# A change to a kernel

A Trainium2 kernel in Tile. Each change is traced through the code before it is run; then its result is given, and at the end why.

## The inputs

From the reference program:

~~~python
D_MODEL = 2048
BATCH = 1
SEQ = 256
DEPTH = 2
CTX_LEN = 256
GRID_W = 64
CHUNK = 128
EPS = 1e-6
A_HEADS = 4
A_DIM = 128
A_WIDTH = A_HEADS * A_DIM
B_HEADS = 8
B_KV_HEADS = 2
HEAD_DIM = 128
B_GROUP = B_HEADS // B_KV_HEADS
B_WIDTH = B_HEADS * HEAD_DIM
B_KV_WIDTH = B_KV_HEADS * HEAD_DIM
WINDOW = 128
ROPE_THETA = 10000.0
ROPE_FREQS = HEAD_DIM // 4
C_GROUPS = 4
C_DIM = 128
C_WIDTH = C_GROUPS * C_DIM
MIX_WIDTH = A_WIDTH + B_WIDTH + C_WIDTH
SPLIT_SIZES = (A_WIDTH, A_WIDTH, A_WIDTH, B_WIDTH, B_KV_WIDTH, B_KV_WIDTH, B_WIDTH, C_WIDTH, C_WIDTH)
IN_COLS = 3 * A_WIDTH + 2 * B_WIDTH + 2 * B_KV_WIDTH + 2 * C_WIDTH
NEG_INF = -1e30
kernel_name = "hybrid_gmlp_swa_fnet_diffusion_trunk"
_drawn_inputs = setup_inputs
def setup_inputs(seed: int = 0) -> dict:
    key = jax.random.key(seed)
    ks = jax.random.split(key, 20)
    nrm = jax.random.normal
    f32 = jnp.float32
    return {
        "x": nrm(ks[0], (BATCH, SEQ, D_MODEL), f32),
        "c": nrm(ks[1], (BATCH, D_MODEL), f32),
        "ctx": nrm(ks[2], (BATCH, CTX_LEN, D_MODEL), f32),
        "c_ctx": nrm(ks[3], (D_MODEL,), f32),
        "w_mod": nrm(ks[4], (DEPTH, D_MODEL, 3 * D_MODEL), f32) * D_MODEL ** -0.5,
        "b_mod": nrm(ks[5], (DEPTH, 3 * D_MODEL), f32) * 0.01,
        "g_pre": 1.0 + 0.01 * nrm(ks[6], (DEPTH, D_MODEL), f32),
        "g_post": 1.0 + 0.01 * nrm(ks[7], (DEPTH, D_MODEL), f32),
        "w_in": nrm(ks[8], (DEPTH, D_MODEL, IN_COLS), f32) * D_MODEL ** -0.5,
        "w_out": nrm(ks[9], (DEPTH, MIX_WIDTH, D_MODEL), f32) * MIX_WIDTH ** -0.5,
        "g_sgu": 1.0 + 0.01 * nrm(ks[10], (DEPTH, A_WIDTH), f32),
        "w_sgu": nrm(ks[11], (DEPTH, A_HEADS, CHUNK, CHUNK), f32) * CHUNK ** -0.5,
        "b_sgu": nrm(ks[12], (DEPTH, A_HEADS, CHUNK), f32) * 0.01,
        "sink": nrm(ks[13], (DEPTH, B_HEADS), f32) * 0.5,
        "w_fourier": nrm(ks[14], (DEPTH, C_GROUPS, C_DIM, C_DIM), f32) * C_DIM ** -0.5,
        "b_fourier": nrm(ks[15], (DEPTH, C_GROUPS, C_DIM), f32) * 0.01,
    }
def setup_inputs(seed=0):
    import zlib
    import numpy as np
    out = dict(_drawn_inputs(seed))
    spreads = {}
    factors = {'b_mod': 3.051,
     'g_pre': 5.301,
     'g_post': 7.411,
     'g_sgu': 8.0,
     'b_sgu': 8.0,
     'sink': 8.0,
     'b_fourier': 8.0}
    for name, (base, spread) in spreads.items():
        noise = np.random.default_rng([zlib.crc32(name.encode()), seed]).standard_normal(out[name].shape)
        drawn = base * np.exp(spread * noise) if base else spread * noise
        out[name] = __import__('jax').numpy.asarray(drawn.astype(out[name].dtype))
    for name, factor in factors.items():
        out[name] = (out[name] * factor).astype(out[name].dtype)
    return out
~~~

## The kernel

This version passes the check below.

~~~python
from contextlib import ExitStack
import concourse.bass as bass
import concourse.tile as tile
from concourse import mybir
from concourse._compat import with_exitstack
F32 = mybir.dt.float32
F32R = mybir.dt.float32r
BF16 = mybir.dt.bfloat16
AF = mybir.ActivationFunctionType
ALU = mybir.AluOpType
P = 128
D = 2048
KT = D // P
S = 256
T = 2 * S
EPS = 1e-6
SCALE = 128 ** -0.5
NEG = -1e30
COL = dict(au=0, av=512, ag=1024, q=1536, k=2560, v=2816, bg=3072, cx=4096, cg=4608)
def units():
    u = []
    u += [("av", COL["av"], 512, 4 * i, 4) for i in range(4)]
    u += [("au01", COL["au"], 256, 8 * i, 8) for i in range(2)]
    u += [(f"au{h}", COL["au"] + 128 * h, 128, 0, 16) for h in (2, 3)]
    u += [(f"cx{h}", COL["cx"] + 128 * h, 128, 0, 16) for h in range(4)]
    u += [(f"ag{h}", COL["ag"] + 128 * h, 128, 0, 16) for h in range(4)]
    u += [(f"cg{h}", COL["cg"] + 128 * h, 128, 0, 16) for h in range(4)]
    u += [(f"k{h}", COL["k"] + 128 * h, 128, 0, 16) for h in range(2)]
    u += [("v", COL["v"], 256, 8 * i, 8) for i in range(2)]
    u += [(f"q{h}", COL["q"] + 128 * h, 128, 0, 16) for h in range(8)]
    u += [(f"bg{h}", COL["bg"] + 128 * h, 128, 0, 16) for h in range(8)]
    return u
UNITS = units()
UIDX = {}
for _i, _u in enumerate(UNITS):
    UIDX.setdefault(_u[0], []).append(_i)
CONST = [("ident", 128), ("sel", 2), ("cos", 256), ("sin", 256), ("m0", 128), ("m1", 128), ("cc", 128),
         ("sc", 128), ("ct", 512), ("nst", 512), ("selq", 512)]
COFF, _o = {}, 0
for _n, _w in CONST:
    COFF[_n] = (_o, _w)
    _o += _w
NCONST = _o
NFIRST = 130
VEC = [("bmod", 48), ("gpre", 16), ("gpost", 16), ("gsgu", 4), ("bf", 4)]
VOFF, _o = {}, 0
for _n, _w in VEC:
    VOFF[_n] = (_o, _w)
    _o += _w
NVEC = _o
@with_exitstack
def trunk_kernel(ctx: ExitStack, tc: tile.TileContext, xT, xhalf, cT, wss, wmod, win, wout, const, vec,
                 wmat, bs, sink, out):
    nc = tc.nc
    V, A, G, PE, DMA = nc.vector, nc.scalar, nc.gpsimd, nc.tensor, nc.sync
    pool = ctx.enter_context(tc.tile_pool(name="sb", bufs=1))
    psum = ctx.enter_context(tc.tile_pool(name="ps", bufs=1, space=bass.MemoryType.PSUM))
    cnt = [0]
    def sb(shape, dt, tag, bufs=1):
        cnt[0] += 1
        return pool.tile(shape, dt, tag=tag, bufs=bufs, name=f"{tag}_{cnt[0]}")
    def w2k(shape, dt=F32):
        return sb(shape, dt, "w2k", 8)
    def mm_ps(name="mm"):
        cnt[0] += 1
        return psum.tile([P, 512], F32, tag="mm", bufs=6, name=f"ps_{name}_{cnt[0]}")
    def ms_ps(name="ms"):
        cnt[0] += 1
        return psum.tile([P, 512], F32, tag="ms", bufs=2, name=f"ps_{name}_{cnt[0]}")
    ct = sb([P, KT, 2], F32, "ct")
    DMA.dma_start(ct, cT)
    vecs = sb([P, 2, NVEC], F32, "vecs")
    DMA.dma_start(vecs, vec)
    cst = sb([P, NCONST], F32, "cst")
    ones = sb([P, P], F32, "ones")
    V.memset(ones, 1.0)
    mhalf = sb([P, 4], F32, "mhalf")
    V.memset(mhalf, -0.5)
    zero4 = sb([P, 4], F32, "zero4")
    V.memset(zero4, 0.0)
    cs = sb([P, KT, 2], F32, "cs")
    A.activation(cs, ct, AF.Silu)
    cpad = sb([P, KT, 32], F32, "kt0")
    V.memset(cpad, 0.0)
    V.tensor_copy(cpad[:, :, 0:2], cs)
    class low:
        def __init__(self, n):
            self.n = n
        def __enter__(self):
            self.p = tc.cur_priority
            tc.cur_priority = self.p + self.n
        def __exit__(self, *a):
            tc.cur_priority = self.p
    def cc(name):
        o, w = COFF[name]
        return cst[:, o:o + w]
    def vc(l, name):
        o, w = VOFF[name]
        return vecs[:, l, o:o + w]
    ident = cc("ident")
    gs = [sb([P, KT, 2], F32, f"gs{l}") for l in range(2)]
    sh = [sb([P, KT, 2], F32, f"sh{l}") for l in range(2)]
    gg = [sb([P, KT, 2], F32, f"gg{l}") for l in range(2)]
    mraws = [0]
    def mod_cols(l, cb, ps8):
        what, j0 = cb // 4, (cb % 4) * 4
        b = vc(l, "bmod")[:, cb * 4:cb * 4 + 4].unsqueeze(2).to_broadcast([P, 4, 2])
        sl = slice(j0, j0 + 4)
        if what == 0:
            V.tensor_tensor(out=sh[l][:, sl], in0=ps8, in1=b, op=ALU.add)
        else:
            dst = (gs if what == 1 else gg)[l][:, sl]
            g = vc(l, "gpre" if what == 1 else "gpost")[:, sl].unsqueeze(2).to_broadcast([P, 4, 2])
            V.scalar_tensor_tensor(out=dst, in0=ps8, scalar=1.0 if what == 1 else 0.0, in1=b,
                                   op0=ALU.add, op1=ALU.add)
            V.tensor_tensor(out=dst, in0=dst, in1=g, op=ALU.mult)
    def mod_start(b):
        ps = ms_ps("mod")
        for kg in range(4):
            if b < 4:
                tags = [f"{t}{8 + 2 * kg + i}" for i in range(2) for t in ("hh", "hl")]
            elif kg % 3 == 2:
                tags = None
            else:
                tags = [f"yo{8 * (b % 2) * 0 + 4 * (kg % 3) + i}" for i in range(4)]
            if tags is None:
                ws = []
                for kk in range(0, 4, 2):
                    w = sb([P, 2, 512], F32, "mraw", 2)
                    DMA.dma_start(w, wss[b, kg][:, kk:kk + 2])
                    ws += [w[:, 0], w[:, 1]]
            else:
                ws = []
                for kk in range(4):
                    w = sb([P, 512], F32, tags[kk])
                    DMA.dma_start(w, wss[b, kg][:, kk])
                    ws.append(w)
            for kk in range(4):
                PE.matmul(ps[32 * kk:32 * kk + 32], cpad[:, kg * 4 + kk], ws[kk], start=kg == 0,
                          stop=kg == 3, tile_position=(0, 32 * kk))
            if kg < 3:
                yield
        r = w2k([P, 512])
        V.tensor_copy(r, ps)
        yield
        ps = ms_ps("modc")
        for j in range(4):
            PE.matmul(ps[:, 2 * j:2 * j + 2], r[:, j * P:(j + 1) * P], cc("sel"), start=True, stop=True)
        v = ps[:, 0:8].rearrange("p (j s) -> p j s", s=2)
        sl = slice(2 * b, 2 * b + 2)
        bm = vc(0, "bmod")
        def wide(c):
            return c.unsqueeze(2).to_broadcast([P, 2, 2])
        V.scalar_tensor_tensor(out=gs[0][:, sl], in0=v[:, 0:2], scalar=1.0, in1=wide(bm[:, 16 + 2 * b:18 + 2 * b]),
                               op0=ALU.add, op1=ALU.add)
        V.tensor_tensor(out=gs[0][:, sl], in0=gs[0][:, sl], in1=wide(vc(0, "gpre")[:, sl]), op=ALU.mult)
        V.tensor_tensor(out=sh[0][:, sl], in0=v[:, 2:4], in1=wide(bm[:, sl]), op=ALU.add)
    def mod_dve(l, cb, red):
        ns = 1 if (l == 1 and cb >= 8) else 2
        acc = None
        for kg in range(4):
            if acc is None:
                acc = sb([P, 2, 512], F32, "macc", 1)
            for kk in range(4):
                if kk % 2 == 0:
                    w = sb([P, 2, 512], F32, "mraw", 2)
                    DMA.dma_start(w, wmod[(cb - 8) if l == 0 else 4 + cb, kg][:, kk:kk + 2])
                for s in range(ns):
                    c = cs[:, kg * 4 + kk, s:s + 1]
                    if kg == 0 and kk == 0:
                        V.tensor_scalar(out=acc[:, s], in0=w[:, kk % 2], scalar1=c, scalar2=None, op0=ALU.mult)
                    else:
                        V.scalar_tensor_tensor(out=acc[:, s], in0=w[:, kk % 2], scalar=c, in1=acc[:, s],
                                               op0=ALU.mult, op1=ALU.add)
            if kg < 3:
                yield
        for s in range(ns):
            t = w2k([P, 512])
            V.transpose(t, acc[:, s])
            V.tensor_reduce(out=red[:, s], in_=t.rearrange("p (b j) -> p b j", j=32),
                            axis=mybir.AxisListType.X, op=ALU.add)
        if ns == 1:
            V.tensor_copy(red[:, 1], red[:, 0])
        yield
    def mod_four(l, cbs):
        red = sb([P, 4, 2, 16], F32, "red", 1)
        for i, cb in enumerate(cbs):
            yield from mod_dve(l, cb, red[:, i])
        later.add(mod_end(l, cbs, red), 45.0)
    def mod_end(l, cbs, red):
        ps = ms_ps("modc")
        for q in range(4):
            PE.matmul(ps[:, 0:32], cc("selq")[:, q * P:(q + 1) * P],
                      red.rearrange("p c s (j q) -> p c s j q", q=4)[:, :, :, :, q], start=q == 0, stop=q == 3)
        for i, cb in enumerate(cbs):
            mod_cols(l, cb, ps[:, 8 * i:8 * i + 8].rearrange("p (s j) -> p j s", s=2))
        yield 0.0
    def mod_rest():
        yield from mod_four(0, range(8, 12))
        yield from mod_four(1, range(4, 8))
        yield from mod_four(1, range(0, 4))
        yield from mod_four(1, range(8, 12))
    mods = mod_rest()
    LAG = 400
    YQ, YA, YB = [3.5, 5], [9.0, 7.0], [2.2, 3.2]
    def mod_step(n=1, lag=LAG):
        with low(lag):
            for _ in range(n):
                next(mods, None)
    class Later:
        def __init__(self):
            self.now, self.tasks = 0.0, []
        def add(self, gen, delay=0.0):
            self.tasks.append([self.now + delay, gen])
        def step(self, t):
            d = next(t[1], None)
            if d is None:
                self.tasks.remove(t)
            else:
                t[0] = max(t[0], self.now) + d
        def tick(self, dt):
            self.now += dt
            for t in list(self.tasks):
                if t[0] <= self.now:
                    self.step(t)
        def flush(self):
            while self.tasks:
                self.step(min(self.tasks, key=lambda t: t[0]))
    later = Later()
    class Stream:
        AHEAD = 3
        def __init__(self):
            self.src, self.out, self.pos, self.stop = [], [], 0, 0
            for l in range(2):
                def half(name, i, h):
                    return win[l, UIDX[name][i], h]
                for i in range(2):
                    self.src += [half("av", 2 * i, 0), half("au01", i, 0), half("av", 2 * i, 1),
                                 half("av", 2 * i + 1, 0), half("au01", i, 1), half("av", 2 * i + 1, 1)]
                for i, u in enumerate(UNITS):
                    if u[0] not in ("av", "au01"):
                        self.src += [win[l, i, 0], win[l, i, 1]]
                for j in range(KT):
                    self.src += [wout[l, j, 0], wout[l, j, 1]]
        def emit(self):
            r = sb([P, 1024], F32, "raw", 4)
            DMA.dma_start(r, self.src[len(self.out)])
            hi = sb([P, 1024], F32R, "whi", 4)
            A.copy(hi, r)
            lo = sb([P, 1024], F32R, "wlo", 4)
            V.tensor_tensor(out=lo, in0=r, in1=hi.bitcast(F32), op=ALU.subtract)
            self.out.append((hi, lo))
        def fetch(self):
            while len(self.out) < min(self.pos + 1 + self.AHEAD, self.stop or len(self.src)):
                self.emit()
        def next(self):
            self.fetch()
            self.pos += 1
            return self.out[self.pos - 1]
    W = Stream()
    def mm3(ps, st, mv, start, stop):
        PE.matmul(ps, st[0], mv[0], start=start, stop=False)
        PE.matmul(ps, st[0], mv[1], start=False, stop=False)
        PE.matmul(ps, st[1], mv[0], start=False, stop=stop)
    def part(w, c):
        return w[0][:, c], w[1][:, c]
    def rstd_cols(sums, n, dim):
        t = sb([P, 4], F32, "rs_a", 2)
        V.tensor_scalar(out=t[:, :n], in0=sums, scalar1=1.0 / dim, scalar2=EPS, op0=ALU.mult, op1=ALU.add)
        r = sb([P, 4], F32, "rs_b", 2)
        G.tensor_tensor(out=r[:, :n], in0=t[:, :n], in1=mhalf[:, :n], op=ALU.pow)
        return r
    def rstd_diag(sums, n, dim):
        r = rstd_cols(sums, n, dim)
        dg = w2k([P, n, P])
        for j in range(n):
            V.tensor_scalar(out=dg[:, j], in0=ident, scalar1=r[:, j:j + 1], scalar2=None, op0=ALU.mult)
        return dg
    def col_sums(ps, q, n, start=True, stop=True):
        if start:
            PE.matmul(ps[:, 0:n], ones, zero4[:, 0:n], start=True, stop=False)
        for j in range(n):
            PE.matmul(ps[:, j:j + 1], q[:, j * P:(j + 1) * P], ones[:, 0:1], start=False, stop=stop and j == n - 1)
    def bcast(dg, n):
        ps = ms_ps("rb")
        PE.matmul(ps[:, 0:n * P], ones, dg.rearrange("p a b -> p (a b)"), start=True, stop=True)
        return ps
    yo = [None] * KT
    hh = [None] * KT
    hl = [None] * KT
    def new_h(k):
        hh[k] = sb([P, T], F32R, f"hh{k}")
        hl[k] = sb([P, T], F32R, f"hl{k}")
    def make_h(l, k, rb, streams):
        t = w2k([P, T])
        for s in streams:
            sl = slice(s * S, (s + 1) * S)
            rsl = slice((s - streams[0]) * S, (s - streams[0] + 1) * S)
            V.scalar_tensor_tensor(out=t[:, sl], in0=yo[k][:, sl], scalar=gs[l][:, k, s:s + 1],
                                   in1=rb[:, rsl], op0=ALU.mult, op1=ALU.mult)
        for s in streams:
            sl = slice(s * S, (s + 1) * S)
            A.activation(hh[k][:, sl], t[:, sl], AF.Identity, bias=sh[l][:, k, s:s + 1])
        for s in streams:
            sl = slice(s * S, (s + 1) * S)
            V.scalar_tensor_tensor(out=hl[k][:, sl], in0=t[:, sl], scalar=sh[l][:, k, s:s + 1],
                                   in1=hh[k][:, sl].bitcast(F32), op0=ALU.add, op1=ALU.subtract)
    def add_sq(acc, src, sl, first):
        if first:
            A.activation(acc[:, sl], src, AF.Square)
        else:
            q = w2k([P, T])
            A.activation(q[:, sl], src, AF.Square)
            V.tensor_tensor(out=acc[:, sl], in0=acc[:, sl], in1=q[:, sl], op=ALU.add)
    FULL, LAT, CTX = slice(0, T), slice(0, S), slice(S, T)
    PASS = 0.648 / T
    def tunit(n, sl=None):
        sl = slice(0, n) if sl is None else sl
        ps = mm_ps("t")
        for k in range(KT):
            if k % 8 == 0:
                w = W.next()
            c = slice((k % 8) * P, (k % 8 + 1) * P)
            mm3(ps[:, sl], part(w, c), (hh[k][:, sl], hl[k][:, sl]), k == 0, k == KT - 1)
            later.tick(PASS * n)
        return ps
    def hold_unit(ws, sl):
        ps = mm_ps("t")
        for k in range(KT):
            c = slice((k % 8) * P, (k % 8 + 1) * P)
            mm3(ps[:, sl], part(ws[k // 8], c), (hh[k][:, sl], hl[k][:, sl]), k == 0, k == KT - 1)
            later.tick(PASS * (sl.stop - sl.start))
        return ps
    def layer(l):
        last = l == 1
        n = S if last else T
        nt = n // P
        ysl = (lambda k: yo[k][:, S:T]) if last else (lambda k: yo[k])
        y1 = {}
        if last:
            a = sb([P, 4, 256], F32, "vv")
            c = [sb([P, 2, S], F32, f"kt{j}") for j in range(2)]
            for j in range(4):
                y1[j], y1[12 + j] = a[:, j], c[j // 2][:, j % 2]
        ytmp = (lambda k: y1.get(k)) if last else ysl
        av = [mm_ps("av") for _ in range(nt)]
        au = [mm_ps("au") for _ in range(2)]
        def start_av(k, ts):
            c = slice((k % 2) * 512, (k % 2 + 1) * 512)
            for t in ts:
                sl = slice(t * P, (t + 1) * P)
                mm3(av[t], (hh[k][:, sl], hl[k][:, sl]), part(avw, c), k == 0, k == KT - 1)
        def start_au(k):
            for j in range(2):
                c = slice((k % 4) * 256 + j * P, (k % 4) * 256 + (j + 1) * P)
                mm3(au[j][:, 0:n], part(auw, c), (hh[k][:, 0:n], hl[k][:, 0:n]), k == 0, k == KT - 1)
            later.tick(PASS * 512 * nt + PASS * n * 2)
        for b in range(KT // 2):
            mod = mod_start(b + 1) if l == 0 and b < 7 else iter(())
            def step():
                next(mod, None)
            k = 2 * b
            prep_h(l, k)
            prep_h(l, k + 1)
            avw = W.next()
            if k % 4 == 0:
                auw = W.next()
            step()
            step()
            start_av(k, range(nt))
            start_au(k)
            step()
            step()
            start_av(k + 1, range(nt // 2))
            step()
            start_av(k + 1, range(nt // 2, nt))
            start_au(k + 1)
        if l == 0:
            for k in range(KT):
                yo[k] = sb([P, T], F32, f"yo{k}")
            DMA.dma_start(cst[:, NFIRST:], const[:, NFIRST:])
        ws = sb([P, 4, P], F32, "ws")
        DMA.dma_start(ws, wmat[l, 0])
        wf = w2k([P, 4, P])
        DMA.dma_start(wf, wmat[l, 1])
        bsb = sb([P, 4, P], F32, "bsb")
        DMA.dma_start(bsb, bs[l][None].to_broadcast([P, 4, P]))
        skb = sb([P, 8], F32, "skb")
        DMA.dma_start(skb, sink[l][None].to_broadcast([P, 8]))
        nskb = sb([P, 8], F32, "nskb")
        V.tensor_scalar(out=nskb, in0=skb, scalar1=-1.0, scalar2=None, op0=ALU.mult)
        def branch_a():
            vt = [w2k([P, 512]) for _ in range(nt)]
            ss = sb([P, 4], F32, "ss")
            for t in range(nt):
                A.activation(vt[t], av[t], AF.Gelu_apprx_tanh)
            for t in range(nt):
                A.activation(av[t], vt[t], AF.Square, accum_out=ss[:, t:t + 1])
            for j in range(2):
                A.activation(ytmp(j), au[j][:, 0:n], AF.Gelu_apprx_tanh)
            r = rstd_cols(ss[:, 0:nt], nt, 512)
            for t in range(nt):
                V.tensor_scalar(out=vt[t], in0=vt[t], scalar1=r[:, t:t + 1], scalar2=None, op0=ALU.mult)
            yield 12.0 if l == 0 else 7.0
            for h in range(4):
                ps = ms_ps("mix")
                for t in range(nt):
                    PE.matmul(ps[:, t * P:(t + 1) * P], vt[t][:, h * P:(h + 1) * P], ws[:, h], start=True, stop=True)
                m = w2k([P, nt, P])
                V.scalar_tensor_tensor(out=m, in0=ps[:, 0:n].rearrange("p (t q) -> p t q", q=P),
                                       scalar=vc(l, "gsgu")[:, h:h + 1],
                                       in1=bsb[:, h].unsqueeze(1).to_broadcast([P, nt, P]),
                                       op0=ALU.mult, op1=ALU.add)
                V.tensor_tensor(out=ytmp(h), in0=ytmp(h), in1=m.rearrange("p t q -> p (t q)"), op=ALU.mult)
                yield (12.0 if h == 1 else 2.0) if l == 0 else (7.0 if h == 1 else 2.0)
        mg = sb([P, 4, 2, P], F32, "mg")
        def fourier_mats():
            for j, nm in enumerate(("cc", "sc")):
                ps = ms_ps("mg")
                PE.matmul(ps, cc(nm), wf.rearrange("p g d -> p (g d)"), start=True, stop=True)
                V.tensor_copy(mg[:, :, j], ps.rearrange("p (g d) -> p g d", d=P))
            yield 0.0
        ctm = cc("ct").rearrange("p (j t) -> p j t", t=S)
        nstm = cc("nst").rearrange("p (j t) -> p j t", t=S)
        def fourier(g, ps):
            x = w2k([P, n])
            A.copy(x, ps[:, 0:n])
            yield 1.8
            z = mm_ps("z")
            for s in range(n // S):
                a = ms_ps("f1")
                for j in range(2):
                    PE.matmul(a[:, j * 256:(j + 1) * 256], x[:, (2 * s + j) * P:(2 * s + j + 1) * P],
                              mg[:, g].rearrange("p a b -> p (a b)"), start=True, stop=True)
                a1 = w2k([P, 2, 256])
                (A.copy if s or last else V.tensor_copy)(a1, a.rearrange("p (j d) -> p j d", d=256))
                yield 1.8
                zs = z[:, s * S:(s + 1) * S]
                for j in range(2):
                    PE.matmul(zs, a1[:, j, 0:P], ctm[:, j], start=j == 0, stop=False)
                    PE.matmul(zs, a1[:, j, P:256], nstm[:, j], start=False, stop=j == 1)
            A.activation(ytmp(12 + g), z[:, 0:n], AF.Identity, bias=vc(l, "bf")[:, g:g + 1])
        def rope(dst, ps):
            rot = sb([P, S], F32, "rot", 2)
            for a in range(4):
                b = a ^ 1
                A.copy(rot[32 * a:32 * a + 32], ps[32 * b:32 * b + 32, 0:S])
            V.tensor_tensor(out=dst, in0=ps[:, 0:S], in1=cc("cos"), op=ALU.mult)
            V.tensor_tensor(out=rot, in0=rot, in1=cc("sin"), op=ALU.mult)
            V.tensor_tensor(out=dst, in0=dst, in1=rot, op=ALU.add)
        kt, vv = [], None
        def attention(h, ps):
            g = h // 4
            q = w2k([P, n])
            rope(q[:, LAT], ps)
            if not last:
                A.copy(q[:, CTX], ps[:, S:T])
            yield YQ[l]
            sc, mx = [], sb([P, 4], F32, "mx", 2)
            for b in range(2):
                s = mm_ps("sc")
                PE.matmul(s, q[:, b * P:(b + 1) * P], kt[g], start=True, stop=False)
                PE.matmul(s[:, (1 - b) * P:(2 - b) * P], ident, cc(f"m{b}"), start=False, stop=True)
                sc.append((s, T))
                V.tensor_reduce(out=mx[:, b:b + 1], in_=s, axis=mybir.AxisListType.X, op=ALU.max)
            if not last:
                s = mm_ps("scc")
                for b in range(2):
                    PE.matmul(s[:, b * S:(b + 1) * S], q[:, S + b * P:S + (b + 1) * P], kt[g][:, CTX],
                              start=True, stop=True)
                sc.append((s, S))
                V.tensor_reduce(out=mx[:, 2:4], in_=s.rearrange("p (b k) -> p b k", k=S),
                                axis=mybir.AxisListType.X, op=ALU.max)
            nm = sb([P, 4], F32, "nm", 2)
            V.tensor_scalar(out=nm[:, :nt], in0=mx[:, :nt], scalar1=-SCALE, scalar2=nskb[:, h:h + 1],
                            op0=ALU.mult, op1=ALU.min)
            es = sb([P, 4], F32, "es", 2)
            A.activation(es[:, :nt], nm[:, :nt], AF.Exp, bias=skb[:, h:h + 1])
            den = sb([P, 4], F32, "den", 2)
            prob = []
            for i, (s, w) in enumerate(sc):
                p = w2k([P, T])
                for b in range(T // w):
                    c = i + b
                    A.activation(p[:, b * w:(b + 1) * w], s[:, b * w:(b + 1) * w], AF.Exp, scale=SCALE,
                                 bias=nm[:, c:c + 1], accum_out=den[:, c:c + 1])
                prob.append(p)
            V.tensor_tensor(out=den[:, :nt], in0=den[:, :nt], in1=es[:, :nt], op=ALU.add)
            V.reciprocal(den[:, :nt], den[:, :nt])
            for i, (s, w) in enumerate(sc):
                for b in range(T // w):
                    c = i + b
                    V.tensor_scalar(out=prob[i][:, b * w:(b + 1) * w], in0=prob[i][:, b * w:(b + 1) * w],
                                    scalar1=den[:, c:c + 1], scalar2=None, op0=ALU.mult)
            yield YA[l]
            o = mm_ps("o")
            pts = []
            for half in range(2 if last else 3):
                tp = ms_ps("tp")
                for j in range(2):
                    for b in range(2):
                        kk = 2 * half + j
                        src = prob[b][:, kk * P:(kk + 1) * P] if half < 2 else \
                            prob[2][:, b * S + j * P:b * S + (j + 1) * P]
                        PE.transpose(tp[:, (2 * j + b) * P:(2 * j + b + 1) * P], src, ident)
                pt = w2k([P, 2, S])
                (V.tensor_copy if half == 1 else A.copy)(pt, tp.rearrange("p (j q) -> p j q", q=S))
                pts.append(pt)
                if half:
                    yield YB[l]
            for kk in range(4):
                PE.matmul(o[:, LAT], vv[:, kk, g * P:(g + 1) * P], pts[kk // 2][:, kk % 2],
                          start=kk == 0, stop=kk == 3)
            if not last:
                for j in range(2):
                    PE.matmul(o[:, CTX], vv[:, 2 + j, g * P:(g + 1) * P], pts[2][:, j], start=j == 0, stop=j == 1)
            V.tensor_copy(ysl(4 + h), o[:, 0:n])
        def gate(k, ps):
            th = w2k([P, n])
            A.activation(th, ps[:, 0:n], AF.Tanh, scale=0.5)
            V.scalar_tensor_tensor(out=th, in0=th, scalar=1.0, in1=ps[:, 0:n], op0=ALU.add, op1=ALU.mult)
            V.scalar_tensor_tensor(out=ysl(k), in0=th, scalar=0.5, in1=ysl(k) if 4 <= k < 12 else ytmp(k), op0=ALU.mult, op1=ALU.mult)
        later.add(branch_a())
        later.add(fourier_mats(), 3.0)
        later.tick(0.0)
        for h in (2, 3):
            ps = tunit(n)
            A.activation(ytmp(h), ps[:, 0:n], AF.Gelu_apprx_tanh)
            mod_step(2 - 2 * l)
        after_start(l)
        for g in range(4):
            ps = tunit(n)
            later.add(fourier(g, ps))
            later.tick(0.0)
            mod_step(1 - l)
        for h in range(4):
            ps = tunit(n)
            gate(h, ps)
            mod_step(1 - l)
        for g in range(4):
            ps = tunit(n)
            gate(12 + g, ps)
            mod_step(2 - 2 * l)
        if last:
            later.flush()
        for j in range(2):
            ps = tunit(T)
            t = sb([P, T], F32, f"kt{j}")
            rope(t[:, LAT], ps)
            A.copy(t[:, CTX], ps[:, S:T])
            kt.append(t)
            mod_step(1 - l)
        vv = sb([P, 4, 256], F32, "vv")
        vps = [mm_ps("v") for _ in range(4)]
        for k in range(KT):
            if k % 4 == 0:
                w = W.next()
            c = slice((k % 4) * 256, (k % 4 + 1) * 256)
            for t in range(4):
                ts = slice(t * P, (t + 1) * P)
                mm3(vps[t][:, 0:256], (hh[k][:, ts], hl[k][:, ts]), part(w, c), k == 0, k == KT - 1)
        for t in range(4):
            A.copy(vv[:, t], vps[t][:, 0:256])
        mod_step(2 - l)
        for h in range(8):
            ps = tunit(n)
            later.add(attention(h, ps))
            later.tick(0.0)
            mod_step()
        for h in range(8):
            ps = tunit(n)
            if h == 7:
                later.flush()
            gate(4 + h, ps)
            mod_step()
        later.flush()
        order = list(range(4)) + list(range(12, 16)) + list(range(4, 12))
        src = [ysl(k) for k in range(KT)]
        for i, k in enumerate(order):
            new_h(i)
            A.copy(hh[i][:, 0:n], src[k])
            V.tensor_tensor(out=hl[i][:, 0:n], in0=src[k], in1=hh[i][:, 0:n].bitcast(F32), op=ALU.subtract)
    def o_evac(l, j, ps, o, acc, streams, first):
        for s in streams:
            sl = slice(s * S, (s + 1) * S)
            osl = slice(0, S) if l == 1 else sl
            A.activation(o[:, osl], ps[:, sl], AF.Copy, scale=gg[l][:, j, s:s + 1])
        sl = slice(streams[0] * S, (streams[-1] + 1) * S)
        add_sq(acc, ps[:, sl], sl, first)
    def out_proj(l):
        acc = sb([P, T], F32, "acc")
        if l == 1:
            for j in range(KT):
                ps = tunit(S)
                o_evac(l, j, ps, yo[j][:, S:T], acc, [0], j == 0)
                mod_step()
            return acc
        for j in range(KT - HELD):
            ps = tunit(T)
            yo[j] = sb([P, T], F32, f"yo{j}")
            o_evac(l, j, ps, yo[j], acc, [0, 1], j == 0)
            mod_step()
        held = []
        W.stop = len(W.src) // 2
        for j in range(KT - HELD, KT):
            held.append([W.next(), W.next()])
            ps = hold_unit(held[-1], LAT)
            yo[j] = sb([P, T], F32, f"yo{j}")
            o_evac(l, j, ps, yo[j], acc, [0], False)
        later.add(boundary(0, acc, [sb([P, 4, S], F32, "raw", 4) for _ in range(4)]), 1.0)
        for j in range(KT - HELD, KT):
            ps = hold_unit(held[j - KT + HELD], CTX)
            with low(200):
                o_evac(l, j, ps, yo[j], acc, [1], False)
        W.stop = 0
        later.flush()
        return acc
    HELD = 2
    rbs = {}
    def boundary(s, acc, x0s):
        sl = slice(s * S, (s + 1) * S)
        for j in range(4):
            DMA.dma_start(x0s[j], xhalf[s, j])
        ps = ms_ps("rs")
        col_sums(ps, acc[:, sl], 2)
        dg = rstd_diag(ps[:, 0:2], 2, D)
        yield 1.8
        r0 = sb([P, S], F32, "rbs", 2)
        V.tensor_copy(r0, bcast(dg, 2)[:, 0:S])
        cs_ps = mm_ps("rs2")
        pend = []
        for k in range(KT):
            V.tensor_tensor(out=yo[k][:, sl], in0=yo[k][:, sl], in1=r0, op=ALU.mult)
            V.tensor_tensor(out=yo[k][:, sl], in0=yo[k][:, sl], in1=x0s[k // 4][:, k % 4], op=ALU.add)
            q = w2k([P, S])
            A.activation(q, yo[k][:, sl], AF.Square)
            pend.append(q)
            if k % 4 == 3:
                yield 3.2
                for i, q in enumerate(pend):
                    col_sums(cs_ps, q, 2, start=k - 3 + i == 0, stop=k - 3 + i == KT - 1)
                pend = []
        dg = rstd_diag(cs_ps[:, 0:2], 2, D)
        yield 1.8
        rb = bcast(dg, 2)
        r = sb([P, S], F32, "rbs", 2)
        V.tensor_copy(r, rb[:, 0:S])
        rbs[s] = r
    def prep_h(l, k):
        new_h(k)
        if l == 0:
            make_h(0, k, rb0, [0, 1])
        else:
            make_h(1, k, rbs[0], [0])
    def after_start(l):
        if l == 1:
            later.add(boundary_ctx())
    LOWB = 100
    def lowered(gen):
        while True:
            with low(LOWB):
                d = next(gen, None)
            if d is None:
                return
            yield d
    def boundary_ctx():
        yield from lowered(boundary(1, state["acc"], [sb([P, 4, S], F32, "raw", 4) for _ in range(4)]))
        for k in range(KT):
            with low(LOWB):
                make_h(1, k, rbs[1], [1])
            if k % 2:
                yield 1.6
    state = {}
    with tc.manual_schedule(engines={mybir.EngineType.PE}):
        DMA.dma_start(cst[:, 0:NFIRST], const[:, 0:NFIRST])
        for k in range(KT):
            yo[k] = sb([P, T], F32, f"yo{k}")
            DMA.dma_start(yo[k], xT[k])
        acc0 = sb([P, T], F32, "acc")
        for k in range(KT):
            add_sq(acc0, yo[k], FULL, k == 0)
        m = mod_start(0)
        for _ in range(3):
            next(m)
        W.fetch()
        ps = ms_ps("rs")
        col_sums(ps, acc0, 4)
        dg = rstd_diag(ps[:, 0:4], 4, D)
        rb = bcast(dg, 4)
        rb0 = w2k([P, T])
        V.tensor_copy(rb0, rb)
        list(m)
        layer(0)
        state["acc"] = out_proj(0)
        layer(1)
        acc = out_proj(1)
        ps = ms_ps("rs")
        col_sums(ps, acc[:, LAT], 2)
        rb = bcast(rstd_diag(ps[:, 0:2], 2, D), 2)
        for k in range(KT):
            V.tensor_tensor(out=yo[k][:, CTX], in0=yo[k][:, CTX], in1=rb[:, 0:S], op=ALU.mult)
            (G if k % 2 else V).tensor_tensor(out=yo[k][:, LAT], in0=yo[k][:, LAT], in1=yo[k][:, CTX], op=ALU.add)
            DMA.dma_start(out[k], yo[k][:, LAT])
def _consts():
    import numpy as np
    f = np.float32
    t, d = np.arange(S), np.arange(P)
    freqs = (f(10000.0) ** (-np.arange(32, dtype=f) / f(32))).astype(f)
    pos = np.stack([t // 64, t % 64]).astype(f)
    ang = (pos[:, :, None] * freqs).astype(f)
    axis, half, fr = d // 64, (d // 32) % 2, d % 32
    a = ang[axis, :, fr]
    cos, sin = np.cos(a), np.sin(a) * np.where(half == 0, -1.0, 1.0)[:, None]
    i, j = np.arange(P)[:, None], np.arange(P)[None, :]
    m0 = np.where(j <= i, 0.0, NEG)
    m1 = np.where(i <= j, 0.0, NEG)
    w = 2 * np.pi * ((i * j) % P) / P
    u = 2 * np.pi * ((t[:, None] * t[None, :]) % S) / S
    nrm = 1.0 / np.sqrt(S * P)
    ctm = (np.cos(u) * nrm).reshape(2, P, S).transpose(1, 0, 2).reshape(P, 2 * S)
    nst = (-np.sin(u) * nrm).reshape(2, P, S).transpose(1, 0, 2).reshape(P, 2 * S)
    sel = np.stack([d % 32 == 0, d % 32 == 1], 1)
    selq = np.concatenate([np.where((j // 32 == q) & (j % 32 == i % 32), 1.0, 0.0) for q in range(4)], 1)
    tab = dict(cos=cos, sin=sin, ident=np.eye(P), m0=m0, m1=m1, cc=np.cos(w), sc=np.sin(w), ct=ctm, nst=nst,
               sel=sel, selq=selq)
    return np.concatenate([tab[n].astype(f) for n, _ in CONST], 1)
def kernel(x, c, ctx, c_ctx, w_mod, b_mod, g_pre, g_post, w_in, w_out, g_sgu, w_sgu, b_sgu, sink,
           w_fourier, b_fourier):
    import numpy as np
    import concourse.bacc as _bacc
    import concourse.tile as _tile
    from concourse import mybir as _mybir
    from concourse.bass_utils import run_bass_kernel_spmd as _run
    A = np.ascontiguousarray
    x, c, ctx, c_ctx, w_mod, b_mod, g_pre, g_post, w_in, w_out, g_sgu, w_sgu, b_sgu, sink, w_fourier, b_fourier = (
        np.asarray(v) for v in (x, c, ctx, c_ctx, w_mod, b_mod, g_pre, g_post, w_in, w_out, g_sgu, w_sgu, b_sgu,
                                sink, w_fourier, b_fourier))
    xs = np.stack([x[0].T, ctx[0].T])
    arrays = {
        "xT": A(np.concatenate([xs[0], xs[1]], 1).reshape(KT, P, T)),
        "xhalf": A(xs.reshape(2, 4, 4, P, S).transpose(0, 1, 3, 2, 4)),
        "cT": A(np.stack([c[0], c_ctx]).reshape(2, KT, P).transpose(2, 1, 0)),
        "wss": A(w_mod[0, :, :2 * D].reshape(4, 4, P, 2, 8, 256)[:, :, :, ::-1].transpose(4, 0, 2, 1, 3, 5)
                 .reshape(8, 4, P, 4, 512)),
        "wmod": A(w_mod.reshape(2, 4, 4, P, 12, 512).transpose(0, 4, 1, 3, 2, 5).reshape(24, 4, P, 4, 512)[8:]),
        "win": A(np.stack([np.stack([
            w_in[l, k0 * P:(k0 + kn) * P, c0:c0 + w].reshape(kn, P, w).transpose(1, 0, 2)
            .reshape(P, 2, 1024).transpose(1, 0, 2) for _, c0, w, k0, kn in UNITS]) for l in range(2)])),
        "wout": A(w_out.reshape(2, KT, P, KT, P)[:, [0, 1, 2, 3, 12, 13, 14, 15, 4, 5, 6, 7, 8, 9, 10, 11]]
                  .reshape(2, 2, 8, P, KT, P).transpose(0, 4, 1, 3, 2, 5).reshape(2, KT, 2, P, 1024)),
        "const": A(_consts()),
        "vec": A(np.concatenate([b_mod.reshape(2, 48, P), g_pre.reshape(2, 16, P), g_post.reshape(2, 16, P),
                                 g_sgu.reshape(2, 4, P), b_fourier], 1).transpose(2, 0, 1)),
        "wmat": A(np.stack([w_sgu.transpose(0, 3, 1, 2), w_fourier.transpose(0, 2, 1, 3)], 1)),
        "bs": A(b_sgu),
        "sink": A(sink),
    }
    nc = _bacc.Bacc("TRN2", target_bir_lowering=False, num_devices=1)
    ins, args = {}, []
    for name, a in arrays.items():
        ins[f"in_{name}_dram"] = a
        args.append(nc.dram_tensor(f"in_{name}_dram", a.shape, _mybir.dt.from_np(a.dtype), kind="ExternalInput").ap())
    args.append(nc.dram_tensor("out_0_dram", (KT, P, S), _mybir.dt.from_np(np.dtype("float32")),
                               kind="ExternalOutput").ap())
    with _tile.TileContext(nc) as tc:
        trunk_kernel(tc, *args)
    r = _run(nc, [ins], core_ids=[0])
    got = r.results[0]["out_0_dram"]
    return np.ascontiguousarray(got.reshape(D, S).T)[None]
~~~

## The check

Each version is built for the chip and then run in the instruction-level simulator with its race detector on. The run must end, and the outputs must be finite and agree with the reference within bounds. A version can fail by a data race, a semaphore race, a deadlock, NaN or inf, wrong values, a read of memory that it has not written, or a refusal by the build. The simulator fills memory that was never written with NaN and refuses most reads of bytes that still belong to an earlier tile. Tile gives a tile its slot at its first write; tiles of one tag take their slots in the order in which the code first writes them, while other ready work may be reordered; a deadlock over slots is found when the kernel is built.

## Change 1, to the kernel above

~~~diff
--- before.py
+++ after.py
@@ -199,10 +199,13 @@
         yield from mod_four(0, range(8, 12))
         yield from mod_four(1, range(4, 8))
         yield from mod_four(1, range(0, 4))
+        while "acc" not in state:
+            yield
         yield from mod_four(1, range(8, 12))
+    state = {}
     mods = mod_rest()
     LAG = 400
-    YQ, YA, YB = [3.5, 5], [9.0, 7.0], [2.2, 3.2]
+    YQ, YA, YB = [3.5, 5.0], [9.0, 8.0], [2.2, 4.0]
     def mod_step(n=1, lag=LAG):
         with low(lag):
             for _ in range(n):
@@ -227,10 +230,12 @@
             while self.tasks:
                 self.step(min(self.tasks, key=lambda t: t[0]))
     later = Later()
+    HELD = 3
     class Stream:
         AHEAD = 3
         def __init__(self):
             self.src, self.out, self.pos, self.stop = [], [], 0, 0
+            self.place = {}
             for l in range(2):
                 def half(name, i, h):
                     return win[l, UIDX[name][i], h]
@@ -242,12 +247,17 @@
                         self.src += [win[l, i, 0], win[l, i, 1]]
                 for j in range(KT):
                     self.src += [wout[l, j, 0], wout[l, j, 1]]
+                if l == 0:
+                    n = len(self.src) - 2 * HELD
+                    self.place[n] = (("mraw", 2), ("mraw", 2))
+                    self.place[n + 1] = (("macc", 1), ("mg", 1))
         def emit(self):
             r = sb([P, 1024], F32, "raw", 4)
             DMA.dma_start(r, self.src[len(self.out)])
-            hi = sb([P, 1024], F32R, "whi", 4)
+            tags = self.place.get(len(self.out), (("whi", 4), ("wlo", 4)))
+            hi = sb([P, 1024], F32R, *tags[0])
             A.copy(hi, r)
-            lo = sb([P, 1024], F32R, "wlo", 4)
+            lo = sb([P, 1024], F32R, *tags[1])
             V.tensor_tensor(out=lo, in0=r, in1=hi.bitcast(F32), op=ALU.subtract)
             self.out.append((hi, lo))
         def fetch(self):
@@ -615,7 +625,6 @@
         W.stop = 0
         later.flush()
         return acc
-    HELD = 2
     rbs = {}
     def boundary(s, acc, x0s):
         sl = slice(s * S, (s + 1) * S)
@@ -625,13 +634,13 @@
         col_sums(ps, acc[:, sl], 2)
         dg = rstd_diag(ps[:, 0:2], 2, D)
         yield 1.8
-        r0 = sb([P, S], F32, "rbs", 2)
-        V.tensor_copy(r0, bcast(dg, 2)[:, 0:S])
+        r0 = bcast(dg, 2)[:, 0:S]
         cs_ps = mm_ps("rs2")
         pend = []
         for k in range(KT):
             V.tensor_tensor(out=yo[k][:, sl], in0=yo[k][:, sl], in1=r0, op=ALU.mult)
-            V.tensor_tensor(out=yo[k][:, sl], in0=yo[k][:, sl], in1=x0s[k // 4][:, k % 4], op=ALU.add)
+            (G if k % 2 and s == 0 else V).tensor_tensor(out=yo[k][:, sl], in0=yo[k][:, sl],
+                                                         in1=x0s[k // 4][:, k % 4], op=ALU.add)
             q = w2k([P, S])
             A.activation(q, yo[k][:, sl], AF.Square)
             pend.append(q)
@@ -670,7 +679,6 @@
                 make_h(1, k, rbs[1], [1])
             if k % 2:
                 yield 1.6
-    state = {}
     with tc.manual_schedule(engines={mybir.EngineType.PE}):
         DMA.dma_start(cst[:, 0:NFIRST], const[:, 0:NFIRST])
         for k in range(KT):
~~~

### Trace

1. Hunks in order.
 - `mod_rest` gains `while "acc" not in state: yield` before its fourth group; `state = {}` moves up.
 - `YA[1]` goes from 7.0 to 8.0 and `YB[1]` from 3.2 to 4.0, so layer 1 attention holds `w2k` tiles longer.
 - `HELD` goes from 2 to 3 and moves above `Stream`.
 - `place` sends two streamed weight pairs to tags `mraw` (2), `macc` (1) and `mg` (1).
 - `boundary` reads `r0` from an `ms` PSUM tile instead of an `rbs` copy.
 - The add in `boundary` goes to GpSimd for odd k when s == 0.

2. Names and shapes. `state` exists before any `next(mods)`, and `HELD` exists before `W = Stream()`. `[P, 1024]` F32R is 4096 bytes per partition. `mraw` and `macc` are `[P, 2, 512]` F32 and `mg` is `[P, 4, 2, P]`, also 4096 bytes each. No tag grows, so no space is added.

3. Which pieces are placed? When l == 0 ends, `len(self.src)` is L0, the same as the `len(W.src) // 2` used for `W.stop`. So n = L0 - 6 is the first half of j = 13, and n + 1 the second. The held loop takes j = 13, 14, 15: six pairs. Two sit in the placed slots, and n+2 to n+5 sit in the four `whi`/`wlo` slots. All six are read again by the CTX pass. Nothing past L0 is emitted: the last `next` before the stop has pos = n - 1 and emits through n + 2.

4. Could the placed tiles collide with modulation tiles still in use? Piece n is emitted when pos = n - 3, the second half of j = 11. Layer 0 steps of `mods`: 4 + 4 + 4 + 8 + 2 + 2 + 8 + 8 = 40. Each `mod_dve` yields 4 times, each `mod_four` 16 times, and three groups 48 times. Step 49, after j = 8, adds the third `mod_end` and stops at the new `yield`. Steps 50 to 53 (j = 9 to 12) only yield there. Hence every earlier `mraw` and `macc` tile is written in the code before piece n, and its readers are V operations that wait on DMA, `cs` and `w2k`, never on the held matmuls. The layer 0 `mg` was last read by `fourier`, flushed before `out_proj`. The placed slots therefore come free without a cycle.

5. The old order started group four in layer 0; does the wait leave enough steps for `gg[1]`? Layer 1 runs `mod_step(0)` up to the K units, then `mod_step(2 - l)` = 1 after V, 8 in the query loop and 8 in the gate loop: 17. The first sees `"acc"` in `state` and reaches the first `mod_dve` yield. The sixteenth reaches the last yield. The seventeenth, after `gate(11)`, runs `later.add(mod_end(l, cbs, red), 45.0)`. The `later.flush()` just below the loop steps it, so `mod_cols` writes `gg[1]` before `out_proj(1)` reads `gg[l][:, j, s:s + 1]`. The count has no slack, and it is exactly enough.

6. Is `sh[1]` ready for layer 1? The third `mod_end` comes 45 after j = 8. Units j = 9 to 12 give about 41.5, so it runs inside the LAT pass of j = 13; in any case `later.flush()` closes `out_proj(0)`. `make_h(1, ...)` follows.

7. Layer 1 uses of the borrowed slots: `mg` is first written by `fourier_mats`, after the CTX matmuls on PE, and `mraw`/`macc` by the fourth group, later still. These writes depend only on earlier PE work.

8. Can the longer delays exhaust eight `w2k` slots? One tick is 0.324 and a unit has 16. For task k, counted from its own start: q at 0; scores at 16 (5.0 takes 16 ticks); transposes at 41 (8.0 takes 25); the value product at 54 (4.0 takes 13). q lives 0 to 16, two probabilities 16 to 41, two `pt` 41 to 54. At tick 41 of a middle task: four probabilities, one q and two new `pt`, 7. At 48 the next-but-one task makes its probabilities: 2 `pt` + 2 + 2 + q = 7, then the next q replaces the old. A modulation `t` or a gate `th` makes 8, and both end on V without later PE work. The bound holds through the last head. `den`, `nm`, `mx` and `es` are used within one step. `o` is first written in the final step.

9. `r0` now holds one of two `ms` banks across the yields of `boundary`. Could PE wait for ever on that tag? Other `ms` users meanwhile are `mix`, `mg`, `f1` and `modc`, each evacuated by V or A, so one bank serves them in turn. Were a tile made to wait for `r0`'s own bank, its release needs the V multiply of k = 15, whose inputs are `yo[15]` and `r0`, both produced by earlier PE work; that multiply waits on no `col_sums` and no `w2k` slot. The squares do take `w2k`, but they come after the multiply on A. The closing `bcast` may take `r0`'s bank once those multiplies finish. No cycle appears.

10. Operand legality. The multiply has `yo` in SBUF and `r0` as its only PSUM input; the Trainium skill's PSUM page allows VectorE one such input. The GpSimd add takes `yo[k]` and `x0s`, both SBUF, and the engine never sees `r0`. Its order behind the V multiply and before the Square is a tracked dependency on the same `yo[k]` slice. `cs_ps` is an `mm` bank, separate from `r0`'s.

11. `HELD = 3` and the column halves: the LAT pass writes `yo[j][:, 0:S]` and `acc` LAT, the CTX pass the other half. `boundary(0)` reads only LAT, after all three LAT evacuations in code. `acc` starts at j = 0, so `first=False` adds to written data. The `raw` tiles for `x0s` follow the last weight raw because `W.stop` is L0.

12. Forecast: nothing above leads to a failure. The riskiest new access is the read of `gg[1]` after only 17 steps, closed by the `later.flush()` behind the gate loop. Next is the `ms` bank kept by `r0`, closed by V multiplies that need no later PE instruction. The version is expected to pass.

Verdict before the run: it passes the check (chance of passing: 84 in 100).

### Result

The version passed the check.

## Why change 1 passed

A near version deadlocked:

~~~text
DeadlockException: Deadlock detected!
Tile mraw_1057_5750 (needed by I-5751, InstDMACopy from kernel.py::167) is waiting for a slot of tag 'mraw' of pool 'sb' (bufs=2); all of that tag's slots are held by mraw_1053_5716, mraw_1054_5718.
Tile macc_1062_5765 (needed by I-5766, InstTensorCopy from kernel.py::256) is waiting for a slot of tag 'macc' of pool 'sb' (bufs=1); all of that tag's slots are held by macc_1023_5524.
Tile raw_1094_6030 (needed by I-6047, InstDMACopy from kernel.py::629) is waiting for a slot of tag 'raw' of pool 'sb' (bufs=4); all of that tag's slots are held by raw_1061_5763, raw_1091_6027, raw_1092_6028, raw_1093_6029.
[cut]
~~~

From that version to this one:

~~~diff
--- before.py
+++ after.py
@@ -200,5 +200,8 @@
         yield from mod_four(1, range(4, 8))
         yield from mod_four(1, range(0, 4))
+        while "acc" not in state:
+            yield
         yield from mod_four(1, range(8, 12))
+    state = {}
     mods = mod_rest()
     LAG = 400
@@ -677,5 +680,4 @@
             if k % 2:
                 yield 1.6
-    state = {}
     with tc.manual_schedule(engines={mybir.EngineType.PE}):
         DMA.dma_start(cst[:, 0:NFIRST], const[:, 0:NFIRST])
~~~

The riskiest spot is lending `mraw`, `macc` and `mg` to weight pieces n and n+1 for the held passes. Both pieces keep their slots until the CTX `hold_unit` calls, which PE issues after the LAT call that needs n+1.

`while "acc" not in state:` keeps modulation out of those tags meanwhile. The 48 steps of three groups end after j = 7. Step 49 calls `later.add` for the third `mod_end` and parks; steps 50 to 53 only yield.

Without the wait, step 49 starts group four and takes `macc`. Piece n then fills both `mraw` slots during j = 11, and step 52 asks for more `mraw`. The accumulator cannot finish without that tile, piece n+1 cannot get `macc`, and the LAT pass of j = 13 cannot run to reach the CTX pass.

The message shows this: `mraw_1057` is blocked by `mraw_1053` and `mraw_1054` (likely piece n's pair), and `macc_1062` by `macc_1023` (likely group four's accumulator). `raw_1061`, numbered just before `macc_1062`, is likely piece n+1's unconverted tile; it keeps `raw_1094` waiting.

The rule, from the message: a tile waits while all slots of its tag are held. The lending and the PE order come from the code.

On a chip. No chip run of this version is shown, and a pass in the simulator leaves that open.

The trace in hindsight. The forecast was right. Step 4 decided it: 40 steps in layer 0, 48 for three groups, step 49 after j = 8, then parking through step 53, so every earlier `mraw` and `macc` user precedes piece n. It closed the cycle that the near version hit. Step 5 closed the price of the wait: 1 + 8 + 8 = 17 steps in layer 1, 16 for the group and one to add `mod_end`, which the flush runs before `gg[1]` is read. One detail of step 4 is false: for b from 4 to 7, `mod_start` also takes `mraw` tiles at kg = 2, and PE matmuls read them, not V operations; PE issues those at the start of layer 0, long before piece n, so the conclusion stands. Step 9 also lists `mg` and `modc` as `ms` users while `r0` is held, but `mod_end` and `fourier_mats` are issued before or after those spans; the list is too long, which does no harm. The other steps hold. The pass settles the open doubts over the eight `w2k` slots in step 8 and the `ms` bank of `r0` in step 9, as far as slot cycles go: the kernel was built.

To carry over. When a change lends a tag's slots to tiles held across passes on an engine with a fixed order, count the steps of every background generator that uses those tags, and check that none is left half-way when the loan begins. Then check that the postponed steps still finish before their results are read.
